# A change to a kernel

A Trainium2 kernel in raw Bass. Each change is traced through the code before it is run; then its result is given, and at the end why.

## The inputs

From the reference program:

~~~python
D_MODEL = 1024
BATCH = 1
SEQ = 256
DEPTH = 2
D_MIX = D_MODEL
GROUP_W = D_MIX // 4
ROPE_THETA = 500000.0
NORM_EPS = 1e-6
Q_BLOCK = 128
NEG = -1e30
FORCE = 1e4
F32 = jnp.float32
MLA_HEADS = 4
MLA_NOPE = 64
MLA_ROPE = 32
MLA_V = GROUP_W // MLA_HEADS
MLA_Q_RANK = 192
MLA_KV_RANK = 128
NSA_HEADS = 4
NSA_HD = GROUP_W // NSA_HEADS
NSA_ROT = NSA_HD // 4
CMP_STRIDE = 16
CMP_LEN = 2 * CMP_STRIDE
SEL_LEN = 64
SEL_TOPN = 16
WINDOW = 512
LRU_W = GROUP_W
LRU_BLOCKS = 4
LRU_BW = LRU_W // LRU_BLOCKS
LRU_C = 8.0
CONV_W = 4
SSD_HEADS = 4
SSD_HD = GROUP_W // SSD_HEADS
SSD_GROUPS = 2
SSD_STATE = 128
SSD_CHUNK = 128
SSD_DI = SSD_HEADS * SSD_HD
SSD_XBC = SSD_DI + 2 * SSD_GROUPS * SSD_STATE
MLA_COLS = MLA_Q_RANK + MLA_KV_RANK + MLA_ROPE
NSA_COLS = NSA_HEADS * NSA_HD + 6 * NSA_HD + 3 * NSA_HEADS
LRU_COLS = 2 * LRU_W
SSD_COLS = SSD_DI + SSD_XBC + SSD_HEADS
IN_COLS = MLA_COLS + NSA_COLS + LRU_COLS + SSD_COLS
D_FF = 3584
N_EXPERTS = 8
TOP_K = 2
~~~

The reference program's inputs, by name, type and shape:

~~~text
x: float32 [1, 256, 1024]
positions: int32 [256]
norm_mix: float32 [2, 1024]
w_in: float32 [2, 1024, 2544]
mla_q_norm: float32 [2, 192]
mla_w_uq: float32 [2, 192, 384]
mla_kv_norm: float32 [2, 128]
mla_w_ukv: float32 [2, 128, 512]
nsa_cmp_pe: float32 [2, 2, 32, 64]
nsa_w_cmp: float32 [2, 2, 2048, 64]
lru_conv_w: float32 [2, 4, 256]
lru_conv_b: float32 [2, 256]
lru_w_gate: float32 [2, 2, 4, 64, 64]
lru_b_gate: float32 [2, 2, 256]
lru_lambda: float32 [2, 256]
ssd_conv_w: float32 [2, 4, 768]
ssd_conv_b: float32 [2, 768]
ssd_dt_bias: float32 [2, 4]
ssd_a_log: float32 [2, 4]
ssd_d: float32 [2, 4]
group_norm: float32 [2, 4, 256]
w_out: float32 [2, 1024, 1024]
norm_ffn: float32 [2, 1024]
ffn_w_gate: float32 [1, 1024, 3584]
ffn_w_up: float32 [1, 1024, 3584]
ffn_w_down: float32 [1, 3584, 1024]
moe_router: float32 [1, 1024, 8]
moe_w_gate: float32 [1, 8, 1024, 3584]
moe_w_up: float32 [1, 8, 1024, 3584]
moe_w_down: float32 [1, 8, 3584, 1024]
norm_final: float32 [1024]
~~~

## The kernel

This version passes the check below. Parts that the changes do not touch are left out, as marked.

~~~python
from contextlib import ExitStack
import numpy as np
import concourse.bass as bass
from concourse import mybir
F32 = mybir.dt.float32
F32R = mybir.dt.float32r
I32 = mybir.dt.int32
U32 = mybir.dt.uint32
ALU = mybir.AluOpType
ACT = mybir.ActivationFunctionType
AX = mybir.AxisListType
P = 128
# ... lines 13 to 23 left out
FC = 512
# ... lines 25 to 27 left out
def trunk(nc, x, positions, norm_mix, w_in, mla_q_norm, mla_w_uq, mla_kv_norm, mla_w_ukv, nsa_cmp_pe,
# ... lines 29 to 32 left out
    S = x.shape[1]
    L = norm_mix.shape[0]
    TB = S // P
    KT = D // P
    FF = ffn_w_gate.shape[2]
    NCH = FF // FC
    FT = FC // P
# ... lines 40 to 52 left out
    MIX_SLOTS, FFN_SLOTS = 14, 6 * NCH
# ... lines 54 to 59 left out
    with ctx:
        def sb(name, shape, dt=F32):
            return ctx.enter_context(nc.sbuf_tensor(name, shape, dt))
        def sem(name):
            return ctx.enter_context(nc.semaphore(name))
# ... lines 65 to 137 left out
        hidT_hi = parts("hidT_hi", 2, FT * P)
        hidT_lo = parts("hidT_lo", 2, FT * P)
# ... lines 140 to 226 left out
        hot = take(2, TB, NE)
        sel = take(TB, NE)
        gatew = take(TB, NE)
        rank1 = take(TB, NE)
        rank = take(TB, JT)
        jgate = take(TB, JT)
        cnt = take(NE)
        ovf = take(NE)
        ovpos = take(NE)
        in_job = take(NE)
        prod8 = take(TB, NE)
        steer_f = take(4)
        topi = sb("topi", [P, TB, 8], U32)
        steer = sb("steer", [1, 4], I32)
        row_from = sb("row_from", [P, 1], U32)
        row_to = sb("row_to", [P, 1], U32)
        normed_rows = nc.dram_tensor("normed_rows", [S, D], F32, kind="Internal").ap()
        sum_rows = nc.dram_tensor("sum_rows", [S + P, D], F32, kind="Internal").ap()
        banks = [ctx.enter_context(nc.psum_tensor(f"bank{i}", [P, 512], F32)) for i in range(8)]
        slot_full = [sem(f"slot_full{i}") for i in range(RING)]
        x_in = [sem(f"x_in{tb}") for tb in range(TB)]
        prow_in, mixw_in, misc_in = sem("prow_in"), sem("mixw_in"), sem("misc_in")
        first_in, first_hi = sem("first_in"), sem("first_hi")
        late_in = sem("late_in")
        pos_in, prow_zero, lru_w_zero = sem("pos_in"), sem("prow_zero"), sem("lru_w_zero")
        consts_ready, inv_ready = sem("consts_ready"), sem("inv_ready")
        pool_chain, dve_chain, act_chain = sem("pool_chain"), sem("dve_chain"), sem("act_chain")
        for_dve, dve_took = sem("for_dve"), sem("dve_took")
        for_act, act_took = sem("for_act"), sem("act_took")
        lam_args, lam_logs, half_b_ready = sem("lam_args"), sem("lam_logs"), sem("half_b_ready")
        rope_args, trig_ready = sem("rope_args"), sem("trig_ready")
        ms_ready, rstd_ready = sem("ms_ready"), sem("rstd_ready")
        hn_ready, proj_done = sem("hn_ready"), sem("proj_done")
        yT_hi_ready, yT_lo_ready = sem("yT_hi_ready"), sem("yT_lo_ready")
# ... lines 261 to 266 stand in the diff
        ym_ready = sem("ym_ready")
        lru_root, lru_diag, lru_rows = sem("lru_root"), sem("lru_diag"), sem("lru_rows")
        o_ready, yn_ready, yT_ready = sem("o_ready"), sem("yn_ready"), sem("yT_ready")
        lru_conv, ssd_conv = sem("lru_conv"), sem("ssd_conv")
        lru_vec, lru_act, ssd_vec, ssd_act = sem("lru_vec"), sem("lru_act"), sem("ssd_vec"), sem("ssd_act")
        hi_ready, lo_ready, units_used = sem("hi_ready"), sem("lo_ready"), sem("units_used")
        hT_hi_ready, ident_ready = sem("hT_hi_ready"), sem("ident_ready")
        mix_in, rdiag_ready = sem("mix_in"), sem("rdiag_ready")
        par_turned, par_taken = sem("par_turned"), sem("par_taken")
        silu_done, hid_ready, hidT_done = sem("silu_done"), sem("hid_ready"), sem("hidT_done")
        hidT_hi_ready, hidT_lo_ready = sem("hidT_hi_ready"), sem("hidT_lo_ready")
        route_logits, route_diff, route_exp = sem("route_logits"), sem("route_diff"), sem("route_exp")
        sel_ready, ranks_done, steer_ready = sem("sel_ready"), sem("ranks_done"), sem("steer_ready")
        pick_ready, slotv_done, from_ready = sem("pick_ready"), sem("slotv_done"), sem("from_ready")
        slotv_took, to_part = sem("slotv_took"), sem("to_part")
        to_ready, hn_stored, sums_stored = sem("to_ready"), sem("hn_stored"), sem("sums_stored")
        xg_in, y_added = sem("xg_in"), sem("y_added")
        sums_in = [sem(f"sums_in{tb}") for tb in range(TB)]
        xg_done, xg_ready = sem("xg_done"), sem("xg_ready")
        xT_hi_ready, xT_lo_ready = sem("xT_hi_ready"), sem("xT_lo_ready")
        y_ready, tok_at_ready, pickT_ready = sem("y_ready"), sem("tok_at_ready"), sem("pickT_ready")
        comb_done, comb_took = sem("comb_done"), sem("comb_took")
        half_added, raw_turned = sem("half_added"), sem("raw_turned")
        raw_act, raw_dve, router_ready = sem("raw_act"), sem("raw_dve"), sem("router_ready")
        pick0_ready, xg0_done, xg0_took = sem("pick0_ready"), sem("xg0_done"), sem("xg0_took")
        x0_hi, x0_lo = sem("x0_hi"), sem("x0_lo")
        hn1_ready = sem("hn1_ready")
        out_ready, out_stored = [sem(f"out_ready{tb}") for tb in range(TB)], sem("out_stored")
        last_hi, last_lo, last_done, last_added = sem("last_hi"), sem("last_lo"), sem("last_done"), sem("last_added")
        PR, n = {}, 0
        for name, rows in (("mix", 8), ("ffn", 8), ("grp", 8), ("lcw", 8), ("lcb", 2), ("lbg", 4), ("lam", 2),
                           ("scw", 24), ("scb", 6), ("kvn", 1), ("qn", 2)):
            PR[name] = n
            n += rows
# ... lines 301 to 314 left out
        for c in range(NCH + 1):
            if c < NCH:
# ... lines 317 to 321 left out
        DENSE = NCH * TB
# ... lines 323 to 327 left out
        def at_down(c, h):
            return AT["down", c] + h
# ... lines 330 to 335 left out
        def _(pe):
            gave = [0, 0]
            def bank(who):
# ... lines 339 to 342 left out
                elif who == 1 and k == 3:
# ... lines 344 to 386 left out
                for l in range(L):
                    pe.transpose(b_par[:, l * P:(l + 1) * P], prow[:, l, :], ident[:, :])
                for l in range(L):
                    for c in range(2):
                        at = 2 * P + (2 * l + c) * (CLEN // 2)
                        mm = pe.transpose(b_par[:, at:at + CLEN // 2], pe_row[:, l, c, :],
                                          ident[0:CLEN // 2, 0:CLEN // 2])
                mm.then_inc(par_turned, 1)
            def products3(o, x_hi, x_lo, w, start, stop, low):
                if low:
                    return pe.matmul(o, x_hi, w, start=False, stop=stop)
                pe.matmul(o, x_hi, w, start=start, stop=False)
                return pe.matmul(o, x_lo, w, start=False, stop=False)
            def parts_of(u0, base, at, low):
                if low:
                    pe.wait_ge(lo_ready, u0 + (at + 1))
                elif isinstance(u0, int) and u0 + at == 0:
                    pe.wait_ge(first_hi, 1)
                else:
                    pe.wait_ge(hi_ready, u0 + (at + 1))
                return (w_lo if low else w_hi)[:, (base + at) % SPLIT, :]
            def ffn(n, base, x_hi, x_lo, u0, s0, more=None, first=False):
                def project(bank0, c, h, at):
                    for low in (False, True):
                        w = parts_of(u0, base, at, low).rearrange("p (k n) -> p k n", k=4)
                        for i in range(n):
                            for k in range(4):
                                t = slice(i * P, (i + 1) * P)
                                if n == TB and bank0 == 0 and c == 0 and i == 0 and k % 2 == 0 and not low:
                                    pe.wait_ge(dve_took, mark["raw", 1] + 2 * h + k // 2 + 1)
                                if first and bank0 == 0 and c == 0 and k % 2 == 0 and not low:
                                    pe.wait_ge(x0_lo, 2 * h + k // 2 + 1)
                                mm = products3(banks[bank0 + (c * n + i) % 2][:, :], x_hi[:, 4 * h + k, t],
                                               x_lo[:, 4 * h + k, t], w[:, k, :], h == 0 and k == 0,
# ... lines 421 to 427 stand in the diff
                        else [(i, low, (0, 1)) for low in (False, True) for i in range(n)]
                    for i, low, halves in order:
                        w = parts_of(u0, base, at_down(c, h), low).rearrange("p (f n) -> p f n", f=2)
                        v = (c * n + i) % 2
                        for half in halves:
                            for f in range(2):
                                t = slice((2 * h + f) * P, (2 * h + f + 1) * P)
                                mm = products3(banks[4 + 2 * i + half][:, :], hidT_hi[:, v, t],
                                               hidT_lo[:, v, t], w[:, f, half * 512:(half + 1) * 512],
                                               c == 0 and h == 0 and f == 0, last and f == 1, low)
                        if n == TB and last and low and (i, halves) != (n - 1, (1,)):
                            mm.then_inc(proj_done, 1)
                        if n == 1 and last and low and halves == (0,):
                            mm.then_inc(half_made, 1)
                    mm.then_inc(units_used, 1)
                def turn_hid(c):
                    for i in range(n):
                        v = (c * n + i) % 2
                        pe.wait_ge(hid_ready, s0 + (c * n + i + 1))
                        for f in range(FT):
                            mm = pe.transpose(banks[2 + v][:, f * P:(f + 1) * P], hid[:, v, f * P:(f + 1) * P],
                                              ident[:, :])
                        mm.then_inc(hidT_done, 1)
                for c in range(NCH):
                    if n == TB and c >= 1:
                        pe.wait_ge(silu_done, s0 + n * c)
                    project(0, c, 0, at_gate(c, 0))
                    if c >= 1:
                        turn_hid(c - 1)
                    project(0, c, 1, at_gate(c, 1))
                    if n == TB and c >= 1:
                        pe.wait_ge(hidT_lo_ready, s0 + n * c)
                    elif n == 1:
                        pe.wait_ge(hidT_lo_ready, s0 + max(c - 1, 0))
                    project(2, c, 0, at_up(c, 0))
                    project(2, c, 1, at_up(c, 1))
                    if more is not None:
# ... lines 465 to 475 stand in the diff
                if l > 0:
                    turn_sums(2 * l)
                p = BASE_MIX[l]
                (qtok, kcat, xb, xbc, qT, kT, nqT, kswT, kcT, ckv, nacs, cvals, cin, xtok, xdt, dec1, kvT2,
                 dec0) = mix_bufs[l]
                def by_token(p, n, first):
                    b = [bank(1), bank(1)]
                    for h in range(2):
                        for low in (False, True):
                            w = parts_of(p, p, h, low).rearrange("p (k n) -> p k n", k=4)
                            opening = p == 0 and h == 0 and not low
                            for ks in ((0, 1), (2, 3)) if opening else (range(4),):
                                if opening and 2 in ks:
                                    pe.wait_ge(hi_ready, 1)
                                for tb in range(TB):
                                    t = slice(tb * P, (tb + 1) * P)
                                    for k in ks:
                                        if first and tb == 0 and k % 2 == 0 and not low:
                                            pe.wait_ge(dve_took, mark["raw", 2 * l] + 2 * h + k // 2 + 1)
                                        mm = products3(b[tb][:, 0:n], hT_hi[:, 4 * h + k, t], hT_lo[:, 4 * h + k, t],
                                                       w[:, k, 0:n], h == 0 and k == 0, h == 1 and k == 3, low)
                                    if h == 1 and low and tb == 0:
                                        give(mm, 1)
                        mm.then_inc(units_used, 1)
                        if p == 0 and h == 0:
                            turn_parameters()
                    filled_by[1].append((units_used, p + 2))
                def by_channel(p, who, z=False, between=None):
                    b = [bank(who) for _ in range(4)]
                    for h in range(2):
                        if h == 1 and between is not None:
                            between()
                        for low in (False, True):
                            w = parts_of(p, p, h, low).rearrange("p (k n) -> p k n", k=4)
                            for i in range(4):
                                for k in range(4):
                                    start, stop = h == 0 and k == 0, h == 1 and k == 3
                                    if z and i >= 2:
                                        t = slice((i - 2) * P, (i - 1) * P)
# ... lines 515 to 524 left out
                        mm.then_inc(units_used, 1)
                    filled_by[who].append((units_used, p + 2))
# ... lines 527 to 575 left out
                for c in range(2):
                    for tb in range(TB):
                        v = utok[:, tb, KV0 + c * HD:KV0 + (c + 1) * HD]
                        t = slice(c * S + tb * P, c * S + (tb + 1) * P)
# ... lines 580 to 765 left out
                def project_output(i):
# ... lines 767 to 775 left out
                    for tb, low, halves in order:
# ... lines 777 to 781 left out
                        for half in halves:
                            for k in range(2):
                                kk, t = 2 * i + k, slice(tb * P, (tb + 1) * P)
# ... lines 785 to 789 left out
                    mm.then_inc(units_used, 1)
# ... lines 791 to 888 left out
            def job(j, u0, s0, spilled=None):
                first = isinstance(j, int) and j == 0
                def more(c):
                    if first and c == 1:
# ... lines 893 to 911 left out
                if not first:
                    pe.wait_ge(xT_lo_ready, j + 1)
                ffn(1, BASE_FFN[1], xT_hi, xT_lo, u0, s0, more, first)
            job(0, BASE_FFN[1], DENSE)
            with pe.Fori(0, NE - 2) as e:
                job(e + 1, e * FFN_SLOTS + (BASE_FFN[1] + FFN_SLOTS), e * NCH + (DENSE + NCH))
            pe.wait_ge(steer_ready, 1)
            novf_r = pe.value_load(steer[0:1, 3:4], min_val=0, max_val=3)
            job(NE - 1, (NE - 1) * FFN_SLOTS + BASE_FFN[1], (NE - 1) * NCH + DENSE)
            with pe.Fori(0, 3) as o:
                pe.matmul(banks[0][:, 0:2 * P], ident[:, :], cbias[:, :], start=True, stop=True)
                with pe.If(novf_r > o):
                    job(o + NE, o * FFN_SLOTS + (BASE_FFN[1] + NE * FFN_SLOTS), o * NCH + (DENSE + NE * NCH), o)
# ... lines 925 to 934 left out
        def _(sp):
# ... lines 936 to 1017 left out
            for half in range(2):
                cols = slice(half * 512, (half + 1) * 512)
# ... lines 1020 to 1144 left out
        def _(act):
# ... lines 1146 to 1166 left out
            act.activation(stat[:, 3:4], ident[:, 0:1], ACT.Copy)
# ... lines 1168 to 1170 left out
            def split(p, dmas=1, n=512):
                fills[p % RING] += 16 * dmas
                act.wait_ge(slot_full[p % RING], fills[p % RING])
                if p >= SPLIT:
                    act.wait_ge(units_used, p - SPLIT + 1)
                dst = w_hi[:, p % SPLIT, :].rearrange("p (k n) -> p k n", k=4)
                act.activation(dst[:, :, 0:n], slot_k(p)[:, :, 0:n], ACT.Copy).then_inc(hi_ready, 1)
            def split_first():
                fills[0] += 16
                act.wait_ge(first_in, 16)
                act.activation(w_hi[:, 0, 0:4 * UA // 2], slot(0)[:, 0:4 * UA // 2], ACT.Copy).then_inc(first_hi, 1)
                act.wait_ge(slot_full[0], fills[0])
                act.activation(w_hi[:, 0, 4 * UA // 2:], slot(0)[:, 4 * UA // 2:], ACT.Copy).then_inc(hi_ready, 1)
            def split_turned(norm, groups=range(4)):
                l, which = divmod(norm, 2)
                c0 = PR["ffn" if which else "mix"]
                for g in groups:
                    n = mark["raw", norm] + g
                    act.wait_ge(*filled_by[0][n])
                    for k in range(2):
                        hi = act.activation(hT_hi[:, 2 * g + k, :], banks[n % 4][:, k * S:(k + 1) * S], ACT.Copy,
                                            scale=par[:, l, c0 + 2 * g + k:c0 + 2 * g + k + 1])
                    hi.then_inc(hT_hi_ready, 1)
            def ffn(n, base, u0, s0, fill0, filled0, ahead, more=None):
                landed = [0] * RING
                def split(at):
                    i = (base + at) % RING
                    landed[i] += 16
                    if at < ahead:
                        return
                    act.wait_ge(slot_full[i], fill0 + (filled0[i] + landed[i]))
                    act.wait_ge(units_used, u0 + (at - SPLIT + 1))
                    act.activation(w_hi[:, (base + at) % SPLIT, :], ring[:, i, :], ACT.Copy).then_inc(hi_ready, 1)
                def turned(c):
                    for i in range(n):
# ... lines 1206 to 1211 stand in the diff
                    if c == 0 and more is not None:
                        more()
                    split(at_up(c, 0))
                    if c >= 1:
                        turned(c - 1)
                    split(at_up(c, 1))
                    act.wait_ge(units_used, u0 + (at_gate(c, 1) + 1))
                    if c == 0 and n == TB:
                        act.wait_ge(rstd_ready, 8)
                    for i in range(n):
                        v = (c * n + i) % 2
                        if n == TB:
                            act.activation(sgate[:, v, :], banks[v][:, :], ACT.Silu, scale=rstd[:, 16 + i:17 + i])\
                                .then_inc(silu_done, 1)
                        else:
                            act.activation(sgate[:, v, :], banks[v][:, :], ACT.Silu).then_inc(silu_done, 1)
                    if c >= 1:
# ... lines 1229 to 1236 stand in the diff
                 dec0) = mix_bufs[l]
                if l == 0:
                    act.wait_ge(dve_took, 1)
                    split_turned(0, (0, 1))
                    split_first()
                    split_turned(0, (2, 3))
                    split(p + 1)
                    for tb in range(TB):
                        mean_square(0, tb, xres[:, tb, :], D, hn[:, tb, :])
                else:
                    split(p)
                    split(p + 1)
                    split_turned(2 * l)
                    for tb in range(TB):
                        act.wait_ge(half_added, 4 + 2 * tb + 2)
                        mean_square(5 * l, tb, xres[:, tb, :], D, hn[:, tb, :])
                split(p + 2, 2, UB + SSD_H)
                if l == 0:
                    act.wait_ge(rope_args, 1)
                    act.activation(trig[:, :, :, :], rr[:, :, :, :], ACT.Sin).then_inc(trig_ready, 1)
                    act.wait_ge(lam_args, 1)
                    act.activation(lru_t[:, :, 1, :], lru_t[:, :, 0, :], ACT.Exp).then_inc(lam_logs, 1)
                    act.wait_ge(lam_logs, 1)
                    act.activation(lru_t[:, :, 3, :], lru_t[:, :, 1, :], ACT.Ln, bias=1.0).then_inc(lam_logs, 1)
                act.wait_ge(rstd_ready, 8 * l + 2)
                for unit, n in ((0, UA), (1, UB + SSD_H)):
                    split(p + 3 + 2 * unit, 1 if unit else 2, 512 if unit else UB + SSD_H)
                    split(p + 4 + 2 * unit)
                    for tb in range(TB):
                        b = filled()
                        act.activation(utok[:, tb, unit * UA:unit * UA + n], b[:, 0:n], ACT.Copy,
                                       scale=rstd[:, 20 * l + tb:20 * l + tb + 1])\
                            .then_inc(act_took, 1)
                b = filled()
                act.activation(rrow[:, :], b[:, 0:S], ACT.Copy).then_inc(act_took, 1)
# ... lines 1272 to 1286 left out
                for i in range(4):
                    b = filled()
                    act.activation(xraw[:, i, 3:3 + S], b[:, 0:S], ACT.Copy).then_inc(act_took, 1)
                for tb in range(TB):
                    b = filled()
                    act.activation(qtok[:, tb, :, :], b[:, 0:MLA_H * QK].rearrange("p (h d) -> p h d", h=MLA_H),
                                   ACT.Copy).then_inc(act_took, 1)
                    v = filled()[:, :].rearrange("p (h d) -> p h d", h=MLA_H)
                    act.activation(kcat[:, tb, :, 0:NOPE], v[:, :, 0:NOPE], ACT.Copy)
                    act.activation(vtok[:, tb, :, 0:HD], v[:, :, NOPE:], ACT.Copy).then_inc(act_took, 1)
                for hp in range(2):
                    b = filled()
                    act.activation(nqT[0:HD, 2 * hp:2 * hp + 2, :],
                                   b[0:HD, :].rearrange("p (h t) -> p h t", h=2), ACT.Copy).then_inc(act_took, 1)
                b = filled()
                act.activation(kvT2[:, :, :], b[:, :].rearrange("p (c t) -> p c t", c=2), ACT.Copy)\
                    .then_inc(act_took, 1)
                b = filled()
                act.activation(kswT[0:HD, :, :], b[0:HD, :].rearrange("p (c t) -> p c t", c=2), ACT.Copy)\
                    .then_inc(act_took, 1)
                for dst in (qT, kT):
                    for hp in range(2):
                        b = filled()
                        act.activation(dst[0:QK, 2 * hp:2 * hp + 2, :],
                                       b[0:QK, :].rearrange("p (h t) -> p h t", h=2), ACT.Copy)\
# ... lines 1312 to 1323 left out
                def turned_probs(n):
# ... lines 1325 to 1327 left out
                    for i in range(1 if br == "cmp" else tb + 1):
                        b = filled()
                        w = P if br == "cmp" else 512
                        act.activation(probT_cmp(n) if br == "cmp" else probT[:, n % 2, i * 512:i * 512 + w], b[:, 0:w],
                                       ACT.Copy)\
                            .then_inc(act_took, 1)
                def turned_output(i, turn):
# ... lines 1335 to 1337 left out
                    for k in range(2):
                        hi = act.activation(yT_hi[:, 2 * i + k, :], banks[at % 4][:, k * S:(k + 1) * S], ACT.Copy,
                                            scale=par[:, l, c0 + k:c0 + k + 1])
                    hi.then_inc(yT_hi_ready, 1)
                for n in range(len(AJ) + 1):
# ... lines 1343 to 1377 left out
                    if n == 6:
                        act.wait_ge(rstd_ready, 8 * l + 4)
                        for tb in range(TB):
                            r0 = 4 * (5 * l + 2) + tb
                            e = act.activation(yn[:, 0, tb, :], oa[:, tb, :], ACT.Copy, scale=rstd[:, r0:r0 + 1])
# ... lines 1383 to 1400 left out
                act.activation(yT_hi[:, 4:6, :], yT[:, 4:6, :], ACT.Copy).then_inc(yT_hi_ready, 1)
# ... lines 1402 to 1407 left out
                if l == 1:
                    for h in range(2):
                        act.wait_ge(raw_turned, h + 1)
                        act.activation(hT[:, 4 * h:4 * h + 4, 0:P],
                                       banks[h][:, :].rearrange("p (k t) -> p k t", k=4), ACT.Copy)\
# ... lines 1413 to 1416 left out
                if l == 1:
                    split(p + 15)
                    act.wait_ge(rstd_ready, 8 * l + 8)
                    act.activation(hn[:, 1, :], xres[:, 1, :], ACT.Copy,
# ... lines 1421 to 1430 left out
            def weighted_output(u0, jobs_before):
                act.wait_ge(units_used, u0)
                act.wait_ge(to_ready, jobs_before + 1)
                for half in range(2):
                    act.activation(ysb[:, half * 512:(half + 1) * 512], banks[4 + half][:, :], ACT.Copy,
                                   scale=slot_w[:, 0:1]).then_inc(y_ready, 1)
            def plain_output(u0):
                act.wait_ge(units_used, u0)
                for half in range(2):
                    act.activation(ysb[:, half * 512:(half + 1) * 512], banks[4 + half][:, :], ACT.Copy)\
                        .then_inc(y_ready, 1)
            def split_tokens(jobs_before, u_read=None):
                act.wait_ge(xg_ready, jobs_before + 1)
                if u_read is not None:
                    act.wait_ge(units_used, u_read)
                act.activation(xT_hi[:, :, :], xg[:, :, :], ACT.Copy).then_inc(xT_hi_ready, 1)
            for q in range(4):
                act.wait_ge(xg0_took, q + 1)
                act.activation(xT_hi[:, 2 * q:2 * q + 2, :], xg[:, 2 * q:2 * q + 2, :], ACT.Copy).then_inc(x0_hi, 1)
            act.wait_ge(x0_hi, 4)
            act.activation(flag2[:, :], ones[:, 0:1], ACT.Copy).then_inc(xT_hi_ready, 1)
            def job(j, u0, s0, spilled=None):
                ahead = 3 if isinstance(j, int) and j == 0 else 0
                def more():
                    if spilled is None:
                        weighted_output(u0, j)
                    else:
                        plain_output(u0)
                ffn(1, BASE_FFN[1], u0, s0, j * PER_JOB, fills, ahead, more)
                split_tokens(j + 1, u0 + (at_up(NCH - 1, 1) + 1))
            job(0, BASE_FFN[1], DENSE)
            with act.Fori(0, NE - 2) as e:
                job(e + 1, e * FFN_SLOTS + (BASE_FFN[1] + FFN_SLOTS), e * NCH + (DENSE + NCH))
            act.wait_ge(steer_ready, 1)
            novf_r = act.value_load(steer[0:1, 3:4], min_val=0, max_val=3)
            job(NE - 1, (NE - 1) * FFN_SLOTS + BASE_FFN[1], (NE - 1) * NCH + DENSE)
            act.wait_ge(y_added, 16 * NE)
            with act.Fori(0, 3) as o:
                with act.If(novf_r > o):
                    job(o + NE, o * FFN_SLOTS + (BASE_FFN[1] + NE * FFN_SLOTS), o * NCH + (DENSE + NE * NCH), o)
# ... lines 1471 to 1473 left out
            for half in range(2):
                if half == 1:
                    act.wait_ge(units_used, novf_r * FFN_SLOTS + (BASE_FFN[1] + NE * FFN_SLOTS))
                act.activation(xT_hi[:, 4 * half:4 * half + 4, :],
                               banks[4 + half][:, :].rearrange("p (k t) -> p k t", k=4), ACT.Copy,
# ... lines 1479 to 1484 left out
        def _(dve):
# ... lines 1486 to 1517 left out
            def rope_start():
# ... lines 1519 to 1527 left out
                for i in range(2):
# ... lines 1529 to 1532 left out
                    for part in PARTS:
                        s_ = src[:, :, :] if src is ang else rr[:, i, :, :]
                        link(dve.scalar_tensor_tensor(out=rr[:, i, :, :], in0=rk[:, i, :, :], scalar=-part, in1=s_,
# ... lines 1536 to 1550 left out
            def split_turned(norm, groups=range(4)):
                l, which = divmod(norm, 2)
                c0 = PR["ffn" if which else "mix"]
                for g in groups:
                    b = filled()
                    dve.wait_ge(hT_hi_ready, 4 * norm + g + 1)
                    for k in range(2):
                        at = 2 * g + k
                        lo = dve.scalar_tensor_tensor(out=hT_lo[:, at, :], in0=b[:, k * S:(k + 1) * S],
                                                      scalar=par[:, l, c0 + at:c0 + at + 1],
                                                      in1=hT_hi[:, at, :].bitcast(F32), op0=ALU.mult, op1=ALU.subtract)
                    take_bank(lo)
            def rope(v, cos, sin, shape):
                n = int(np.prod(shape[1:]))
                names = " ".join("abc"[:len(shape) - 1])
                r = [rt[:, i, 0:n].rearrange(f"p ({names}) -> p {names}", **dict(zip("bc", shape[2:])))
                     if len(shape) > 2 else rt[:, i, 0:n] for i in range(4)]
                after(chain[0])
                for i, (a, t) in enumerate(((v[0], cos), (v[1], sin), (v[1], cos), (v[0], sin))):
                    made = step(dve.tensor_tensor(r[i], a, t, ALU.mult))
                after(made)
                step(dve.tensor_tensor(v[0], r[0], r[1], ALU.subtract))
                return dve.tensor_tensor(v[1], r[2], r[3], ALU.add)
            def split(p, n=512):
                dve.wait_ge(hi_ready, p + 1)
                hi = w_hi[:, p % SPLIT, :].bitcast(F32).rearrange("p (k n) -> p k n", k=4)
                dst = w_lo[:, p % SPLIT, :].rearrange("p (k n) -> p k n", k=4)
                dve.tensor_tensor(dst[:, :, 0:n], slot_k(p)[:, :, 0:n], hi[:, :, 0:n], ALU.subtract)\
                    .then_inc(lo_ready, 1)
            def add_sums(stage, unit):
                for tb in range(TB):
                    for half in range(2):
                        if (tb, half) == (TB - 1, 1):
                            dve.wait_ge(units_used, unit + 1)
                        else:
                            dve.wait_ge(proj_done, 3 * stage + 2 * tb + half + 1)
                        r = xres[:, tb, half * 512:(half + 1) * 512]
                        dve.tensor_tensor(r, r, banks[4 + 2 * tb + half][:, :], ALU.add).then_inc(half_added, 1)
            def ffn(n, base, u0, s0, ahead, more=None):
                def split(at):
                    if at < ahead:
                        return
                    dve.wait_ge(hi_ready, u0 + (at + 1))
                    v = (base + at) % SPLIT
                    dve.tensor_tensor(w_lo[:, v, :], ring[:, (base + at) % RING, :], w_hi[:, v, :].bitcast(F32),
                                      ALU.subtract).then_inc(lo_ready, 1)
                def turned(c):
                    for i in range(n):
                        v = (c * n + i) % 2
# ... lines 1600 to 1605 stand in the diff
                    if c == 0 and n == TB:
                        dve.wait_ge(rstd_ready, 8)
                    for i in range(n):
                        v = (c * n + i) % 2
                        if n == TB:
                            dve.scalar_tensor_tensor(out=hid[:, v, :], in0=banks[2 + v][:, :],
                                                     scalar=rstd[:, 16 + i:17 + i], in1=sgate[:, v, :],
                                                     op0=ALU.mult, op1=ALU.mult).then_inc(hid_ready, 1)
                        else:
                            dve.tensor_tensor(hid[:, v, :], sgate[:, v, :], banks[2 + v][:, :], ALU.mult)\
                                .then_inc(hid_ready, 1)
                for c in range(NCH):
                    split(at_gate(c, 0))
                    split(at_gate(c, 1))
                    if c == 1:
                        hidden(0)
                        if more is not None:
                            more(0)
                    split(at_up(c, 0))
                    if c >= 1:
                        turned(c - 1)
                    split(at_up(c, 1))
                    if c >= 1:
                        split(at_down(c - 1, 0))
                        split(at_down(c - 1, 1))
                        hidden(c)
# ... lines 1632 to 1639 stand in the diff
                 dec0) = mix_bufs[l]
                if l > 0:
                    split_turned(2 * l)
                if l == 0:
                    split_turned(0, (0, 1))
                    split(p)
                    split_turned(0, (2, 3))
                    split(p + 1)
                    b = banks[7]
                    dve.wait_ge(par_turned, 1)
                    rows = b[:, 0:2 * P].rearrange("p (l c) -> p l c", l=L)
                    link(dve.tensor_copy(par[:, :, KT:], rows[:, :, KT:]))
                    link(dve.tensor_copy(par[:, 1, 0:KT], rows[:, 1, 0:KT]))
                    dve.tensor_copy(pe_t[:, :, :, :], b[:, 2 * P:2 * P + L * CLEN]
                                              .rearrange("p (l c j) -> p l c j", l=L, c=2)).then_inc(par_taken, 1)
                    dve.wait_ge(par_taken, 1)
                else:
                    split(p + 1)
                link(dve.memset(lraw[:, 0:2, 0:3], 0.0))
                link(dve.memset(xraw[:, :, 0:3], 0.0))
                if l == 0:
                    lam_start()
                    rope_start()
                split(p + 2, UB + SSD_H)
                dve.wait_ge(rstd_ready, 8 * l + 2)
                for tb in range(TB):
                    ins = dve.tensor_scalar(rdiag[:, tb, :], ident[:, :], rstd[:, 20 * l + tb:20 * l + tb + 1], None,
                                            ALU.mult)
                tell(ins, "rdiag", rdiag_ready)
                if l > 0:
                    dve.wait_ge(late_in, 16 * 2)
                    link(dve.memset(router[:, KT * NE:RW + (KT - 1) * NE], 0.0))
                    gain = par[:, 1, PR["ffn"]:PR["ffn"] + KT].unsqueeze(2).broadcast_to([P, KT, NE])
# ... lines 1673 to 1767 left out
                for half in range(2):
                    r = slice(half * HD, (half + 1) * HD)
# ... lines 1770 to 1799 left out
                def weights_of(n, sums):
                    br, tb = AJ[n]
                    weighed[n] = step(dve.reciprocal(coef[:, n, :], sums))
                    if br != "mla":
                        i = ("cmp", "sel", "win").index(br)
# ... lines 1805 to 1829 left out
                def turned_output(i):
# ... lines 1831 to 1833 left out
                    for k in range(2):
                        lo = dve.scalar_tensor_tensor(out=yT_lo[:, 2 * i + k, :], in0=b[:, k * S:(k + 1) * S],
                                                      scalar=par[:, l, c0 + k:c0 + k + 1],
                                                      in1=yT_hi[:, 2 * i + k, :].bitcast(F32), op0=ALU.mult,
                                                      op1=ALU.subtract)
                    empty_bank(lo)
                g = lraw[:, 2:4, 3:3 + S]
                for n in range(len(AJ) + 2):
# ... lines 1842 to 1970 left out
                    if n == 9:
# ... lines 1972 to 1979 left out
                        dve.tensor_tensor(yT_lo[:, 4:6, :], yT[:, 4:6, :], yT_hi[:, 4:6, :].bitcast(F32), ALU.subtract)\
# ... lines 1981 to 1998 left out
            def rows_to(jobs_before):
# ... lines 2000 to 2005 left out
                dve.tensor_tensor(row_to[:, :], slotv[:, 0:1], spare_part[:, :], ALU.subtract).then_inc(to_ready, 1)
# ... lines 2007 to 2027 left out
            link(dve.tensor_tensor(topw[:, 0, :], top[:, :, 1], top[:, :, 0], ALU.subtract))
# ... lines 2029 to 2082 left out
            def split_tokens(jobs_before):
                dve.wait_ge(xT_hi_ready, jobs_before + 1)
                dve.tensor_tensor(xT_lo[:, :, :], xg[:, :, :], xT_hi[:, :, :].bitcast(F32), ALU.subtract)\
# ... lines 2086 to 2089 left out
            def spill(o):
                link(dve.scalar_tensor_tensor(out=in_job[:, :], in0=ovpos[:, :], scalar=float(o + 1), in1=ovf[:, :],
                                              op0=ALU.is_equal, op1=ALU.mult))
                pickj = in_job[:, :].unsqueeze(1).broadcast_to([P, TB, NE])
                for src, dst in ((rank1, rank), (gatew, jgate)):
                    link(dve.tensor_tensor(prod8[:, :, :], src[:, :, :], pickj, ALU.mult))
                    link(dve.tensor_reduce(dst[:, :, NE + o:NE + o + 1], prod8[:, :, :], AX.X, ALU.add))
                link(dve.tensor_scalar(rank[:, :, NE + o:NE + o + 1], rank[:, :, NE + o:NE + o + 1], -1.0 - P, None,
                                       ALU.add))
                link(dve.tensor_tensor(prod8[:, 0, :], in_job[:, :], iota[:, 0:NE], ALU.mult))
                link(dve.tensor_reduce(steer_f[:, o:o + 1], prod8[:, 0, :], AX.X, ALU.add))
# ... lines 2101 to 2110 left out
            def split0(q):
                dve.wait_ge(x0_hi, q + 1)
                dve.tensor_tensor(xT_lo[:, 2 * q:2 * q + 2, :], xg[:, 2 * q:2 * q + 2, :],
                                  xT_hi[:, 2 * q:2 * q + 2, :].bitcast(F32), ALU.subtract).then_inc(x0_lo, 1)
            gathered0(0)
            for q in range(4):
                if q < 3:
                    gathered0(q + 1)
                if q == 2:
                    dve.tensor_copy(flag[:, 0:1], ones[:, 0:1]).then_inc(xg_ready, 1)
                split0(q)
            dve.wait_ge(x0_lo, 4)
            dve.tensor_copy(flag[:, 0:1], ones[:, 0:1]).then_inc(xT_lo_ready, 1)
            split(BASE_FFN[1] + 1)
            split(BASE_FFN[1] + 2)
            def turned_picks(jobs_before, spilled):
                dve.wait_ge(slotv_took, jobs_before)
                for tb in range(TB):
                    ins = dve.tensor_scalar(tok_at[:, tb:tb + 1], slotv[:, 0:1], float(-tb * P), None, ALU.add)
                ins.then_inc(tok_at_ready, 1)
                dve.wait_ge(tok_at_ready, spilled)
                for tb in range(TB):
                    dve.tensor_scalar(pickT[:, tb, :], iota[:, :], tok_at[:, tb:tb + 1], slotv[:, 1:2],
                                      ALU.is_equal, ALU.mult)
                    dve.tensor_scalar(last_pick[:, tb, :], iota[:, :], tok_at[:, tb:tb + 1], None, ALU.is_equal)
                dve.tensor_copy(last_w[:, :], slotv[:, 1:2]).then_inc(pickT_ready, 1)
            def add_combined(tb, b0, blocks_before):
                dve.wait_ge(comb_done, blocks_before + 1)
                for half in range(2):
                    r = xres[:, tb, half * 512:(half + 1) * 512]
                    ins = dve.tensor_tensor(r, r, banks[b0 + half][:, :], ALU.add)
                ins.then_inc(comb_took, 1)
            def job(j, u0, s0, spilled=None):
                first = isinstance(j, int) and j == 0
                def more(c):
                    if first and c == 0:
                        gates_of_tokens()
# ... lines 2148 to 2156 stand in the diff
                    if c == 2:
                        if rows_in_dram(j, spilled):
                            rows_to(j + 1)
                        elif spilled is None:
                            turned_picks(j + 1, 1)
                        else:
                            turned_picks(j + 1, spilled + 2)
                        picks(j + 1)
                    if c == 3:
                        rows_from(j + 1)
                    if c == 5:
                        gathered(j + 1)
                ffn(1, BASE_FFN[1], u0, s0, 3 if first else 0, more)
                split_tokens(j + 1)
            job(0, BASE_FFN[1], DENSE)
            with dve.Fori(0, NE - 2) as e:
                job(e + 1, e * FFN_SLOTS + (BASE_FFN[1] + FFN_SLOTS), e * NCH + (DENSE + NCH))
            dve.wait_ge(steer_ready, 1)
            novf_r = dve.value_load(steer[0:1, 3:4], min_val=0, max_val=3)
            job(NE - 1, (NE - 1) * FFN_SLOTS + BASE_FFN[1], (NE - 1) * NCH + DENSE)
            for tb in range(TB):
                dve.wait_ge(sums_in[tb], 16)
            with dve.Fori(0, 3) as o:
                with dve.If(novf_r > o):
                    job(o + NE, o * FFN_SLOTS + (BASE_FFN[1] + NE * FFN_SLOTS), o * NCH + (DENSE + NE * NCH), o)
            for half in range(2):
                part = slice(4 * half, 4 * half + 4)
                dve.wait_ge(last_hi, half + 1)
                dve.scalar_tensor_tensor(out=xT_lo[:, part, :],
                                         in0=banks[4 + half][:, :].rearrange("p (k t) -> p k t", k=4),
                                         scalar=last_w[:, 0:1], in1=xT_hi[:, part, :].bitcast(F32), op0=ALU.mult,
                                         op1=ALU.subtract).then_inc(last_lo, 1)
            cols = [slice(0, 512), slice(512, 1024)]
# ... lines 2190 to 2229 left out
~~~

## The check

Each version is built for the chip and then run in the instruction-level simulator with its race detector on. The run must end, and the outputs must be finite and agree with the reference within bounds. A version can fail by a data race, a semaphore race, a deadlock, NaN or inf, wrong values, a read of memory that it has not written, or a refusal by the build. The simulator fills memory that was never written with NaN and refuses most reads of bytes that still belong to an earlier tile. The race detector takes semaphore waits and drains, with what follows from them, as order. Queue order serves between TensorE's matmuls and transposes, except in the row-tile case below; on another engine it does not order a compute instruction's write after an earlier compute instruction's read, whatever the distance. It also counts as data races, when nothing orders them, two engines on one PSUM bank and 32-partition quadrant, reads included; two matmuls from different row tiles of one tiling mode into one bank and quadrant; and two Pool instructions in which different Q7 cores both read or both write the same 16 partitions, the cores being counted from each operand's start partition. A wait on an engine's compute instruction covers its earlier compute instructions. Most reads of SBUF or PSUM bytes last written under another tensor's name are refused, padding included.

## Change 1, to the kernel above

~~~diff
--- before.py
+++ after.py
@@ -261,6 +261,8 @@
         spread_ready = sem("spread_ready")
         sum_cols = sem("sum_cols")
         half_made, last_sums = sem("half_made"), sem("last_sums")
+        left_hi = sem("left_hi")
+        left_lo = sem("left_lo")
         cn_ready = sem("cn_ready")
         qk_roped, nsa_roped, cin_ready, gate_th = sem("qk_roped"), sem("nsa_roped"), sem("cin_ready"), sem("gate_th")
         exp_ready, masked = sem("exp_ready"), sem("masked")
@@ -421,7 +423,9 @@
                                                h == 1 and k == 3, low)
                     mm.then_inc(units_used, 1)
                 def down(c, h):
-                    if h == 0:
+                    if n == TB and c == NCH - 1 and h == 0:
+                        pe.wait_ge(left_lo, TB)
+                    elif h == 0 or (n == TB and c == NCH - 1):
                         pe.wait_ge(hidT_lo_ready, s0 + n * (c + 1))
                     last = c == NCH - 1 and h == 1
                     order = [(i, low, (half,)) for i in range(n) for half in range(2) for low in (False, True)] if last \
@@ -465,11 +469,9 @@
                         more(c)
                     if c >= 1:
                         down(c - 1, 0)
-                        if c == NCH - 1 and n == 1:
+                        if c == NCH - 1:
                             turn_hid(c)
                         down(c - 1, 1)
-                if n > 1:
-                    turn_hid(NCH - 1)
                 down(NCH - 1, 0)
                 down(NCH - 1, 1)
             for l in range(L):
@@ -1206,6 +1208,16 @@
                         v = (c * n + i) % 2
                         act.wait_ge(hidT_done, s0 + (c * n + i + 1))
                         act.activation(hidT_hi[:, v, :], banks[2 + v][:, :], ACT.Copy).then_inc(hidT_hi_ready, 1)
+                def turned_half(h):
+                    part = slice(2 * h * P, 2 * (h + 1) * P)
+                    act.wait_ge(units_used, u0 + (at_down(NCH - 2, h) + 1))
+                    for v in range(TB):
+                        act.wait_ge(hidT_done, s0 + ((NCH - 1) * TB + v + 1))
+                        if h == 1:
+                            act.wait_ge(left_lo, v + 1)
+                        act.activation(hidT_hi[:, ((NCH - 1) * TB + v) % 2, part],
+                                       banks[2 + ((NCH - 1) * TB + v) % 2][:, part], ACT.Copy)\
+                            .then_inc(hidT_hi_ready if h else left_hi, 1)
                 for c in range(NCH):
                     split(at_gate(c, 0))
                     split(at_gate(c, 1))
@@ -1229,8 +1241,13 @@
                         split(at_down(c - 1, 0))
                         split(at_down(c - 1, 1))
                 split(at_down(NCH - 1, 0))
-                turned(NCH - 1)
+                if n == TB:
+                    turned_half(0)
+                else:
+                    turned(NCH - 1)
                 split(at_down(NCH - 1, 1))
+                if n == TB:
+                    turned_half(1)
             for l in range(L):
                 p = BASE_MIX[l]
                 (qtok, kcat, xb, xbc, qT, kT, nqT, kswT, kcT, ckv, nacs, cvals, cin, xtok, xdt, dec1, kvT2,
@@ -1600,6 +1617,16 @@
                         dve.wait_ge(hidT_hi_ready, s0 + (c * n + i + 1))
                         dve.tensor_tensor(hidT_lo[:, v, :], banks[2 + v][:, :], hidT_hi[:, v, :].bitcast(F32),
                                           ALU.subtract).then_inc(hidT_lo_ready, 1)
+                def turned_half(h):
+                    part = slice(2 * h * P, 2 * (h + 1) * P)
+                    for v in range(TB):
+                        if h == 0:
+                            dve.wait_ge(left_hi, v + 1)
+                        else:
+                            dve.wait_ge(hidT_hi_ready, s0 + ((NCH - 1) * TB + v + 1))
+                        i = ((NCH - 1) * TB + v) % 2
+                        dve.tensor_tensor(hidT_lo[:, i, part], banks[2 + i][:, part], hidT_hi[:, i, part].bitcast(F32),
+                                          ALU.subtract).then_inc(hidT_lo_ready if h else left_lo, 1)
                 def hidden(c):
                     dve.wait_ge(units_used, u0 + (at_up(c, 1) + 1))
                     dve.wait_ge(silu_done, s0 + n * (c + 1))
@@ -1632,8 +1659,13 @@
                         if more is not None:
                             more(c)
                 split(at_down(NCH - 1, 0))
-                turned(NCH - 1)
+                if n == TB:
+                    turned_half(0)
+                else:
+                    turned(NCH - 1)
                 split(at_down(NCH - 1, 1))
+                if n == TB:
+                    turned_half(1)
             for l in range(L):
                 p = BASE_MIX[l]
                 (qtok, kcat, xb, xbc, qT, kT, nqT, kswT, kcT, ckv, nacs, cvals, cin, xtok, xdt, dec1, kvT2,
@@ -2148,9 +2180,9 @@
                     if first and c == 1:
                         rows_from(0)
                         crowded()
-                    if first and c in (3, 4, 6):
-                        spill((3, 4, 6).index(c))
-                    if first and c == 6:
+                    if first and c in (1, 3, 4):
+                        spill((1, 3, 4).index(c))
+                    if first and c == 4:
                         steered()
                     if c < TB and spilled is not None:
                         add_combined(c, 6, spilled * 2 + c)
~~~

### Trace

1. Hunks in order.
   - New semaphores `left_hi`, `left_lo`.
   - PE `down`: new waits for the last dense chunk.
   - PE loop: `turn_hid(NCH - 1)` moves between `down(5,0)` and `down(5,1)` for the dense call too.
   - ACT: new `turned_half(h)`, touching banks 2 and 3 and `hidT_hi`. The ACT tail calls it on both sides of `split(at_down(NCH - 1, 1))`.
   - DVE: new `turned_half(h)` for `hidT_lo`, and the same tail.
   - DVE `more`: `spill` moves from c = 3, 4, 6 to 1, 3, 4, and `steered` from 6 to 4.

2. Numbers. D_FF = 3584 and FC = 512 give NCH = 7. S = 256 gives TB = 2, and FT = 4. The dense call has n = 2. Jobs have n = 1 and start at `DENSE = NCH * TB` = 14, so the printed bases allow exactly one dense call, with s0 = 0. The absolute waits `left_lo >= TB` and `left_hi >= v + 1` therefore need no base. The `n == TB` guards keep jobs away from both semaphores.

3. Does the half split match what PE reads? `down(c,h)` reads `t = slice((2 * h + f) * P, ...)`: h = 0 takes columns 0..255, h = 1 takes 256..511. `part = slice(2 * h * P, 2 * (h + 1) * P)` gives the same ranges. Chunk 6 uses v = (12+i)%2 = 0, 1, and chunk 5 uses (10+i)%2 = 0, 1, so chunk 6 overwrites exactly chunk 5's slots. That makes the overwrite the main hazard.

4. ACT overwriting `hidT_hi` half 0 while PE may still run `down(5,1)`. ACT waits `units_used >= u0 + at_down(5,0) + 1`. The increment sits on the last matmul of `down(5,0)`, and matmuls complete in program order, so its half 0 reads are over. `down(5,1)` reads columns 256..511 only. For h = 1 ACT waits for `at_down(5,1) + 1`, which ends the half 1 reads. The byte ranges stay disjoint throughout.

5. DVE also read chunk 5's `hidT_hi` in `turned(5)`. PE's `down(5,0)` waited `hidT_lo_ready >= 12`, which follows those reads and DVE's own writes of `hidT_lo`. ACT's `units_used` wait inherits that order, and DVE's `left_hi` wait inherits it again. DVE's half 0 write of `hidT_lo` is thus ordered after PE's reads of half 0. Its half 1 write waits `hidT_hi_ready >= 13 + v`, which ACT raises only after the `down(5,1)` wait.

6. Banks 2 and 3, by hand.
   - PE transposes i = 0 into bank 2 (`hidT_done` 13) and i = 1 into bank 3 (14).
   - ACT reads bank 2 half 0 after 13 and raises `left_hi` to 1. DVE then reads bank 2 while ACT waits for 14 and reads bank 3.
   - DVE reads bank 3 after `left_hi` 2, then `left_lo` is 2.
   - ACT half 1, v = 0: `act.wait_ge(left_lo, v + 1)` = 1 means DVE has left bank 2. For v = 1 it needs 2, so DVE has left bank 3.
   - DVE half 1 on bank 2 waits `hidT_hi_ready` 13, after ACT's read of that bank, and on bank 3 waits 14.
   
   No two engines meet on one bank.

7. Can the moved `turn_hid(6)` write bank 2 or 3 too early? It waits `hid_ready >= 13` and 14, raised by DVE's `hidden(6)` instructions that read the up products from those banks. Each wait is on the same bank's reader. While PE continues with `down(5,1)` it writes banks 4..7 only.

8. Does PE read complete operands? `down(6,0)` waits `left_lo >= 2`: both slots, half 0, low part, and each follows ACT's high part through `left_hi`. `down(6,1)` enters the `elif` through `n == TB and c == NCH - 1` and waits `hidT_lo_ready >= 14`. Chunks 0..5 give 12 increments and `turned_half(1)` gives 2, so it is met exactly. `hidT_hi_ready` also ends at 14, the base jobs expect.

9. Deadlock? PE now stops at `turn_hid(6)` before `down(5,1)`. DVE reaches `hidden(6)` only after `split(at_down(5,1))`, which needs ACT's split, which needs `units_used` at `at_down(5,1) - SPLIT + 1`. Any SPLIT of at least 1 asks at most for `down(5,0)`, already issued. ACT's silu of chunk 6 comes before those splits and waits only for gate units.
   
   In the tail, ACT `split(at_down(6,0))` needs at most `down(5,1)`, which PE issues with no hidT wait. ACT `turned_half(0)` needs transposes already issued. ACT `split(at_down(6,1))` needs at most `down(6,0)`. `down(6,0)` needs `left_lo` 2, made by DVE before its own `split(at_down(6,1))`, and the lo part of unit `down(6,0)`, split earlier on both engines. Then `turned_half(1)` needs only `down(5,1)` and `left_lo`. There is no cycle. Ring refill lines on SP are left out, but splits keep their order.

10. Later users of banks 2 and 3, such as `turn_sums` in layer 1. Previously `down(6,0)` covered all evacuation; now `down(6,1)`'s wait for 14 does. PE issues `turn_sums` after it, so the reads are still finished.

11. Semaphore races. `left_hi` is raised by ACT only and `left_lo` by DVE only. The h = 1 increments go to the old semaphores, again one engine each. No wait can be met by different engines' increments.

12. Spill timing. `more(1)` runs `rows_from(0)`, `crowded()`, then `spill(0)`. `spill` reads `ovpos`, `ovf`, `rank1`, `gatew`; the names `ovpos` and `ovf` suggest `crowded` as their writer, but that body is left out. Is `crowded`'s last instruction waited for before `spill(0)` reads? Formerly two chunks lay between them. The surrounding style puts every such step through `link(...)`, but the decisive line is not printed. `gatew` comes from `gates_of_tokens()` at c = 0, with DVE work between.

13. `spill` writes columns `NE + o` of `rank` and `jgate`, scratch `prod8`, `in_job` and `steer_f[o]`, each through `link`. `picks(1)` at c = 2 now follows `spill(0)` and presumably uses job column 1, disjoint from 8..10. At c = 4 `spill(2)` precedes `steered()`, so all three `steer_f` entries exist. `steer_ready` is raised earlier; the printed waits are `>= 1` after the Fori and tolerate that. The spilled columns are needed only by later jobs.

14. Weighing: the riskiest new access is ACT's write of `hidT_hi` half 0 beside `down(5,1)`, closed by `act.wait_ge(units_used, u0 + (at_down(NCH - 2, h) + 1))` and the disjoint column ranges. All operands keep the dtypes and memories of `turned`. The remaining doubt is the unseen end of `crowded()` before `spill(0)`, which could be a same-engine race. The forecast is a pass.

Verdict before the run: it passes the check (chance of passing: 85 in 100).

### Result

The version passed the check. It also gave the right result on a Trainium2 chip.

## Why change 1 passed

A near version failed with a data race:

~~~text
PsumBankConflict: PSUM bank conflict (core 0): Activation READ(bank2) and the earlier DVE READ(bank2) both use PSUM bank 2, partitions 0-31, and nothing orders them: the earlier instruction is DVE instruction #372 and engine Activation is only synchronized with DVE instructions through #370.
Prior Instruction I-9602 : DVE TensorTensor wait:S[left_hi]>=1 out=[dt.float32r@hidT_lo_52_set:[[1024, 128], [1, 256]]] in=[dt.float32@bank2_set:[[512, 128], [1, 256]], dt.float32@hidT_hi_51_set:[[1024, 128], [1, 256]]] op=AluOpType.subtract  update:S[left_lo]++1
[cut]
~~~

From that version to this one:

~~~diff
--- before.py
+++ after.py
@@ -1214,4 +1214,6 @@
                     for v in range(TB):
                         act.wait_ge(hidT_done, s0 + ((NCH - 1) * TB + v + 1))
+                        if h == 1:
+                            act.wait_ge(left_lo, v + 1)
                         act.activation(hidT_hi[:, ((NCH - 1) * TB + v) % 2, part],
                                        banks[2 + ((NCH - 1) * TB + v) % 2][:, part], ACT.Copy)\
~~~

`turned_half` lets ACT and DVE visit each of banks 2 and 3 twice: ACT copies half 0, DVE subtracts half 0, ACT copies half 1, DVE subtracts half 1. The weak hand-over is ACT's second visit, because its other waits do not cover DVE's first subtract. `hidT_done` counts PE transposes, and `units_used` up to `at_down(NCH - 2, 1) + 1` counts PE work that never waits on DVE's half 0.

The only difference from the near version is `if h == 1: act.wait_ge(left_lo, v + 1)`. Without it the checker reported ACT's read of bank 2 unordered against DVE #372. That is a `TensorTensor` that waits for `left_hi` >= 1, reads 256 columns of bank 2 and raises `left_lo`: DVE's half 0, v = 0. ACT was synchronized only through #370. With the line, v = 0 needs `left_lo` 1 and v = 1 needs 2, one per bank.

The halves use different columns, but the rule goes by bank and 32-partition quadrant, reads included. The message applies it, and the Trainium skill's PSUM page measures two-engine reads raising `PSUM_COLLISION`, with mostly wrong data. The opposite hand-overs are closed by `left_hi` and `hidT_hi_ready`, and the write over chunk 5's `hidT_hi` by the `units_used` wait.

The trace in hindsight. The forecast was right. Step 6 decided it: it walked both banks through four visits and named `act.wait_ge(left_lo, v + 1)` as what keeps ACT's second visit behind DVE's first, the very line the near version lacks. Step 14 ranked the `hidT_hi` overwrite of steps 4 and 5 as riskier; that order is also sound, but no printed failure tests it.

Slots 0 and 1, `hid_ready` and `hidT_done` 13 and 14, `left_lo` 2 and `hidT_lo_ready` 14 all recount.

Steps 12 and 13 rested on left-out bodies (`crowded`, `picks`, `steered`), and step 9 on the unseen SP refill. The pass settles for the checker step 12's doubt about `crowded()` before `spill(0)` and step 9's about a deadlock.

To carry over. When an evacuation of a PSUM bank by two engines is split into column halves, check each return of one engine to the bank for a wait on the other engine's last access there, two reads of different columns included.
